# A change to a kernel

A Trainium2 kernel in Tile. Each change is traced through the code before it is run; then its result is given, and at the end why.

## The inputs

From the reference program:

~~~python
D_MODEL = 1024
BATCH = 1
SEQ = 256
DEPTH = 2
GRID_W = 64
CTX_LEN = 256
EPS = 1e-6
N_MOD = 9
MIX_W = D_MODEL
POOL_W = MIX_W // 4
GLA_W = MIX_W // 4
ATT_W = MIX_W // 4
FNET_W = MIX_W - POOL_W - GLA_W - ATT_W
POOL_WINDOWS = (2, 4, 8, 16)
POOL_GW = POOL_W // len(POOL_WINDOWS)
GLA_HEADS = 4
GLA_DV = GLA_W // GLA_HEADS
GLA_DK = GLA_DV // 2
GLA_RANK = 16
GLA_TAU = 16.0
GLA_CHUNK = 64
ATT_HD = 64
ATT_QH = ATT_W // ATT_HD
ATT_KVH = 2
ATT_GROUP = ATT_QH // ATT_KVH
ROPE_FREQS = ATT_HD // 4
ROPE_THETA = 10000.0
Q_BLOCK = 128
FNET_HEADS = 4
FNET_HD = FNET_W // FNET_HEADS
D_FF = 2816
PROJ_SIZES = (POOL_W,
              GLA_HEADS * GLA_DK, GLA_HEADS * GLA_DK, GLA_W, GLA_RANK, GLA_RANK, GLA_W,
              ATT_QH * ATT_HD, ATT_KVH * ATT_HD, ATT_KVH * ATT_HD,
              FNET_W)
D_IN = sum(PROJ_SIZES)
kernel_name = 'hybrid_parallel_group_diffusion_block'
_drawn_inputs = setup_inputs
def setup_inputs(seed: int = 0) -> dict:
    key = jax.random.key(seed)
    ks = jax.random.split(key, 24)
    f32 = jnp.float32
    L, D = DEPTH, D_MODEL
    def nrm(k, shape, s):
        return jax.random.normal(k, shape, f32) * s
    return {
        'x': nrm(ks[0], (BATCH, SEQ, D), 1.0),
        'c': nrm(ks[1], (BATCH, D), 1.0),
        'ctx': nrm(ks[2], (BATCH, CTX_LEN, D), 1.0),
        'c_ctx': nrm(ks[3], (D,), 1.0),
        'w_mod': nrm(ks[4], (L, D, N_MOD * D), 0.5 * D ** -0.5),
        'b_mod': nrm(ks[5], (L, N_MOD * D), 0.01),
        'norm_g': 1.0 + nrm(ks[6], (L, 3, D), 0.02),
        'ffn_wg': nrm(ks[7], (L, 2, D, D_FF), D ** -0.5),
        'ffn_wu': nrm(ks[8], (L, 2, D, D_FF), D ** -0.5),
        'ffn_wd': nrm(ks[9], (L, 2, D_FF, D), D_FF ** -0.5),
        'w_in': nrm(ks[10], (L, D, D_IN), D ** -0.5),
        'w_out': nrm(ks[11], (L, MIX_W, D), MIX_W ** -0.5),
        'pool_w': nrm(ks[12], (L, len(POOL_WINDOWS), POOL_GW, POOL_GW), POOL_GW ** -0.5),
        'pool_scale': 1.0 + nrm(ks[13], (L, POOL_W), 0.1),
        'gla_wa': nrm(ks[14], (L, 2, GLA_RANK, GLA_HEADS * GLA_DK), GLA_RANK ** -0.5),
        'gla_ba': nrm(ks[15], (L, 2, GLA_HEADS * GLA_DK), 0.1),
        'gla_norm': 1.0 + nrm(ks[16], (L, GLA_DV), 0.02),
        'att_qnorm': 1.0 + nrm(ks[17], (L, ATT_HD), 0.02),
        'att_knorm': 1.0 + nrm(ks[18], (L, ATT_HD), 0.02),
        'fnet_w': nrm(ks[19], (L, FNET_W, FNET_W), FNET_W ** -0.5),
        'final_norm': 1.0 + nrm(ks[20], (D,), 0.02),
    }
def setup_inputs(seed=0):
    import zlib
    import numpy as np
    out = dict(_drawn_inputs(seed))
    spreads = {}
    factors = {'b_mod': 4.073,
     'norm_g': 5.725,
     'pool_scale': 2.929,
     'gla_ba': 8.0,
     'gla_norm': 8.0,
     'att_qnorm': 8.0,
     'att_knorm': 8.0,
     'final_norm': 2.955}
    for name, (base, spread) in spreads.items():
        noise = np.random.default_rng([zlib.crc32(name.encode()), seed]).standard_normal(out[name].shape)
        drawn = base * np.exp(spread * noise) if base else spread * noise
        out[name] = __import__('jax').numpy.asarray(drawn.astype(out[name].dtype))
    for name, factor in factors.items():
        out[name] = (out[name] * factor).astype(out[name].dtype)
    return out
~~~

## The kernel

This version passes the check below. Parts that the changes do not touch are left out, as marked.

~~~python
from contextlib import ExitStack
import numpy as np
import concourse.bass as bass
import concourse.tile as tile
from concourse import mybir
from concourse._compat import with_exitstack
F32 = mybir.dt.float32
F32R = mybir.dt.float32r
U8 = mybir.dt.uint8
AF = mybir.ActivationFunctionType
ALU = mybir.AluOpType
AX = mybir.AxisListType
PSUM = bass.MemoryType.PSUM
P = 128
D = 1024
KB = D // P
NL = 256
T = 512
EPS = 1e-6
DFF = 2816
PARTS = ((0, 8), (8, 8), (16, 6))
LEVELS = (64, 32, 16, 8, 4, 2, 1)
CONST_COLS = (("trif", 128), ("trib", 128), ("strf", 128), ("strb", 128), ("hm", 256))
MIXC = sum(n for _, n in CONST_COLS)
# ... lines 25 to 49 left out
    sc = 1.0 / np.sqrt(256.0 * 64.0)
# ... lines 51 to 67 left out
    lm = np.zeros((P, len(LEVELS), P), np.float32)
# ... lines 69 to 73 left out
def backbone_kernel(ctx: ExitStack, tc: tile.TileContext, a: dict, out: bass.AP):
    nc = tc.nc
    V, A, TE, SY = nc.vector, nc.scalar, nc.tensor, nc.sync
    cpool = ctx.enter_context(tc.tile_pool(name="cpool", bufs=1))
    wpool = ctx.enter_context(tc.tile_pool(name="wpool", bufs=3))
    npool = ctx.enter_context(tc.tile_pool(name="npool", bufs=1))
    ps = ctx.enter_context(tc.tile_pool(name="ps", bufs=1, space=PSUM))
    uid = [0]
    def nm(s):
        uid[0] += 1
        return f"{s}_{uid[0]}"
    DENSE_BANKS = {"mm": (0, 1, 2), "pa": (3, 4), "sc": (5,), "pt": (6,), "aux": (7,)}
    MIXER_BANKS = {"mm": (0, 1), "pa": (2, 3), "sc": (4, 5), "pt": (6,), "aux": (7,)}
    banks = dict(DENSE_BANKS)
    taken = {}
    def bank(tag="mm", lab="b"):
        own = banks[tag]
        taken[tag] = taken.get(tag, -1) + 1
        return ps.tile([P, 512], F32, tag=f"bank{own[taken[tag] % len(own)]}", name=nm(lab), bufs=1)
    GQ = nc.gpsimd
    base = cpool.tile([P, 6 * P], F32, name="base")
# ... lines 95 to 98 left out
    mhalf = cpool.tile([P, 8], F32, name="mhalf")
    V.memset(mhalf, -0.5)
    oneb = cpool.tile([P, 1], F32, name="oneb")
    V.memset(oneb, 1.0)
    xT = cpool.tile([P, KB, T], F32, name="xT")
    modT = [cpool.tile([P, 9, KB, 2], F32, name=f"modT{l}") for l in range(2)]
    gsc = [cpool.tile([P, 3, KB, 2], F32, name=f"gsc{l}") for l in range(2)]
    gate = [cpool.tile([P, 2, KB, 2], F32, name=f"gate{l}") for l in range(2)]
    scc = cpool.tile([P, KB, 2], F32, name="scc")
    vt = [cpool.tile([P, P], F32, name=f"vt{i}") for i in range(2)]
    def conditioning(sp):
        crow = sp.tile([16, P], F32, name="crow")
        SY.dma_start(crow[0:8, :], a["c"].rearrange("o (r q) -> (o r) q", q=P))
        SY.dma_start(crow[8:16, :], a["c_ctx"].rearrange("(r q) -> r q", q=P))
        A.activation(scc[:, 0, 0:1], oneb, AF.Silu)
        pt = bank("aux", lab="pt")
        TE.transpose(pt[:, 0:16], crow, ident[0:16, 0:16])
        A.activation(scc, pt[:, 0:16].rearrange("p (v k) -> p k v", v=2), AF.Silu)
    def small_vectors(sp):
        vrow = [sp.tile([P, P], F32, name=f"vrow{l}") for l in range(2)]
# ... lines 119 to 131 left out
    def load_tokens(sp, tiles):
        n_ = 0
        ss = sp.tile([P, 4], F32, name="ss0")
        junk = sp.tile([P, D], F32, tag="mh", name="junk", bufs=3)
# ... lines 136 to 149 left out
    class First:
        def __init__(self, sp, raws):
            self.sp, self.raws = sp, raws
            self.cp = sp.tile([P, KB, P], F32R, name="cparts")
            V.memset(self.cp.bitcast(F32), 0.0)
            cv = self.cp[:, :, 0:4].rearrange("p k (v h) -> p k v h", h=2)
            A.copy(cv[:, :, :, 0], scc)
            V.tensor_tensor(cv[:, :, :, 1], scc, cv[:, :, :, 0].bitcast(F32), ALU.subtract)
        def load(self, kb):
            raw = self.raws[kb // 2 % 2][:, kb % 2]
            for m in range(2):
                SY.dma_start(raw[:, :, m * P:(m + 1) * P],
                             a["w_mod"][0, :, m * D + kb * P:m * D + (kb + 1) * P].rearrange("(k p) c -> p k c", p=P))
            return raw
        def make(self, kb, raw):
# ... lines 165 to 167 left out
            for q in range(2):
                hi = self.sp.tile([P, 4, 256], F32R, tag="mh", name=nm("mh"), bufs=3)
                lo = self.sp.tile([P, 4, 256], F32R, tag="ml", name=nm("ml"), bufs=3)
# ... lines 171 to 176 left out
            mrow = self.sp.tile([4, 256], F32, tag="mrow", name=nm("mrow"), bufs=2)
# ... lines 178 to 181 left out
            msum = self.sp.tile([P, 2, 2], F32, tag="msum", name=nm("msum"), bufs=2)
# ... lines 183 to 191 left out
    nx = {"raw": 2, "hi": 2}
    def pick(tag, nb, own):
        if own is None:
            turn[tag] += 1
            own = not xtra or turn[tag] % (nb + nx[tag]) < nb
        if own or not xtra:
            return dict(pool=wpool, tag=tag, bufs=nb)
        return dict(pool=xtra[-1], tag="x" + tag, bufs=nx[tag])
    def rawtile(own=None):
        k = pick("raw", 2, own)
        return k.pop("pool").tile([P, 8, 256], F32, name=nm("raw"), **k)
    def wload(src, n, own=None, pin=False):
        raw = rawtile(own)
        ins = SY.dma_start(raw[:, 0:n, 0:src.shape[1]], src.rearrange("(k p) c -> p k c", p=P))
        if pin:
            tc.keep_in_program_order(ins)
        return raw
    def wtiles(own=None):
        k = pick("hi", 3, own)
        pool, tag = k.pop("pool"), k.pop("tag")
        return (pool.tile([P, 8, P], F32R, tag=tag, name=nm("hi"), **k),
                pool.tile([P, 8, P], F32R, tag=tag + "l", name=nm("lo"), **k))
    def wsplit(raw, n, c0, own=None, pin=False):
        hi, lo = wtiles(own)
        i0 = A.copy(hi[:, 0:n, :], raw[:, 0:n, c0:c0 + P])
        i1 = V.tensor_tensor(lo[:, 0:n, :], raw[:, 0:n, c0:c0 + P], hi[:, 0:n, :].bitcast(F32), ALU.subtract)
        if pin:
            tc.keep_in_program_order(i0)
            tc.keep_in_program_order(i1)
        return hi, lo
    def ffn_raw(l, i, kind, f2, own=None, pin=False):
        w = a["ffn_wg" if kind == "g" else "ffn_wu"][l, i]
        return wload(w[:, f2 * 256:f2 * 256 + 256], KB, own, pin)
    def ffn_first(l, i):
        raws = {(k, 0): ffn_raw(l, i, k, 0, True) for k in ("g", "u")}
        return raws, {(k, f): wsplit(raws[k, 0], KB, f * P, True) for k, f in (("g", 0), ("u", 0), ("g", 1))}
    def mix_first(l):
        wi = a["w_in"][l]
        raw_r = wload(wi[:, 768:800], KB, True)
        raw_qk = wload(wi[:, 256:512], KB, True)
        rw = wtiles(True)[0]
        A.copy(rw[:, :, 0:32], raw_r[:, :, 0:32])
        V.tensor_tensor(rw[:, :, 32:64], raw_r[:, :, 0:32], rw[:, :, 0:32].bitcast(F32), ALU.subtract)
        return rw, [wsplit(raw_qk, KB, c, True) for c in (0, P)]
    def mm3(o, whl, ahl, kbs, n, tok0=0, first=True, last=True, k0=0):
        wh, wl = whl
        ah, al = ahl
        for q, kb in enumerate(kbs):
            st = first and q == 0
            sp_ = last and q == len(kbs) - 1
            mh = ah[:, k0 + kb, tok0:tok0 + n]
            TE.matmul(o, wh[:, kb, :], mh, start=st, stop=False)
            TE.matmul(o, wh[:, kb, :], al[:, k0 + kb, tok0:tok0 + n], start=False, stop=False)
            TE.matmul(o, wl[:, kb, :], mh, start=False, stop=sp_)
    def mod_finish(l, m0, m1, nv=2):
        for m in range(m0, m1):
            if m in (1, 4, 7):
                g = m // 3
                V.scalar_tensor_tensor(gsc[l][:, g, :, 0:nv], modT[l][:, m, :, 0:nv], 1.0,
                                       vt[l][:, 72 + 8 * g:80 + 8 * g, None].broadcast_to((P, KB, nv)),
                                       op0=ALU.add, op1=ALU.mult)
            if m in (2, 8):
                V.tensor_scalar_mul(gate[l][:, m // 6, :, 0:nv], modT[l][:, m, :, 0:nv], 0.5)
    class Mods:
        def __init__(self, pool, l, m0, m1):
            self.pool, self.l, self.m0, self.m1 = pool, l, m0, m1
            self.red = pool.tile([P, 9, 2, 32], F32, tag=f"red{m0}", name=nm("red"))
            self.steps = self._steps()
        def nvec(self, m):
            return 1 if self.l == 1 and m >= 5 else 2
        def _steps(self):
            l = self.l
            for m in range(self.m0, self.m1):
                nv = self.nvec(m)
                acc = [self.pool.tile([P, D], F32, tag=f"acc{v}", name=nm("acc")) for v in range(nv)]
                for kb in range(KB):
                    wm = self.pool.tile([P, D], F32, tag="wmb", name=nm("wmb"), bufs=2)
# ... lines 269 to 279 left out
                for v in range(nv):
                    tr = self.pool.tile([P, D], F32, tag="tr", name=nm("tr"))
# ... lines 282 to 298 left out
            yield
        def run(self, n=1):
            for _ in range(n):
                if next(self.steps, "end") == "end":
                    return False
            return True
    def rsqrt(out, ps, tmp, scale):
        n = out.shape[-1]
        V.tensor_scalar(tmp, ps, scale, EPS, op0=ALU.mult, op1=ALU.add)
        nc.gpsimd.tensor_tensor(out, tmp, mhalf[:, 0:n], ALU.pow)
    class Stats:
        def __init__(self, S):
            self.S, self.n = S, len(S) * NL
            self.acc = npool.tile([P, T], F32, tag="ssacc", name=nm("ssacc"))
            self.sq = None
            self.pb = {}
            self.rr = {}
        def add(self, kb, s=None):
# ... lines 317 to 320 left out
            if kb < KB - 1:
                sq = npool.tile([P, T], F32, tag="sq", name=nm("sq"))
# ... lines 323 to 325 left out
            if self.sq is None:
                self.sq = npool.tile([P, T], F32, tag="sqz", name=nm("sqz"))
            A.activation(self.sq[:, c], xT[:, kb, c], AF.Square)
        def fin(self, s, bc=True):
            pt = bank("sc", lab="ss")
            for k in range(2):
                c = slice((2 * s + k) * P, (2 * s + k + 1) * P)
                TE.matmul(pt[:, k:k + 1], self.acc[:, c], ones[:, 0:1], start=True, stop=False)
                TE.matmul(pt[:, k:k + 1], self.sq[:, c], ones[:, 0:1], start=False, stop=True)
            self.spread(s, pt[:, 0:2], bc)
        def spread(self, s, ss, bc=True, pb=None):
            ms = npool.tile([P, 2], F32, tag="ms", name=nm("ms"), bufs=2)
            rr = npool.tile([P, 2], F32, tag="rr", name=nm("rr"), bufs=2)
            rsqrt(rr, ss, ms, 1.0 / D)
            self.rr[s] = rr
            if not bc:
                return
            pb = bank(("pt", "aux")[s], lab="pb")[:, 0:NL] if pb is None else pb[:, s * NL:(s + 1) * NL]
            for k in range(2):
                TE.matmul(pb[:, k * P:(k + 1) * P], rr[:, k:k + 1].broadcast_to((P, P)), ident, start=True, stop=True)
            self.pb[s] = pb
    def adaln_kb(st, l, g, msh, xhl, s, kb):
        xh, xl = xhl
        c = slice(s * NL, (s + 1) * NL)
        tt = npool.tile([P, NL], F32, tag="tt", name=nm("tt"), bufs=3)
        V.scalar_tensor_tensor(tt, xT[:, kb, c], gsc[l][:, g, kb, s:s + 1], st.pb[s],
                               op0=ALU.mult, op1=ALU.mult)
        sh = modT[l][:, msh, kb, s:s + 1]
        A.activation(xh[:, kb, c], tt, AF.Identity, bias=sh)
        V.scalar_tensor_tensor(xl[:, kb, c], tt, sh, xh[:, kb, c].bitcast(F32), op0=ALU.add, op1=ALU.subtract)
    def xtiles():
        return tuple(npool.tile([P, KB, T], F32R, tag=x, name=nm(x)) for x in ("xh", "xl"))
    def adaln(st, l, g, msh):
        xhl = xtiles()
        for s in st.S:
            for kb in range(KB):
                adaln_kb(st, l, g, msh, xhl, s, kb)
        return xhl
    def residual(o, m, gt, s):
        c = slice(s * NL, (s + 1) * NL)
        V.scalar_tensor_tensor(xT[:, m, c], o[:, c], gt[:, m, s:s + 1], xT[:, m, c], op0=ALU.mult, op1=ALU.add)
    def down(m_raw, nk, order, yhl, gt, S, new, bg=(), nxt=None, done=lambda m: None):
        n = len(S) * NL
        for mp in range(0, KB, 2):
            last = mp == KB - 2 and new is not None
            rd = m_raw(mp, False if last else None)
            if not last:
                for j in range(2):
                    m = mp + j
                    po = bank(("mm", "pa")[j], lab="po")
                    mm3(po[:, 0:n], wsplit(rd, nk, j * P), yhl, order, n)
                    for s in S:
                        residual(po, m, gt, s)
                    if new is not None:
                        new.add(m)
                        done(m)
                    for f in bg:
                        f()
                continue
            ws = [wsplit(rd, nk, j * P, False) for j in range(2)]
            if nxt:
                ahead.append(nxt())
            pos = [bank(("mm", "pa")[j], lab="po") for j in range(2)]
            for s in S:
                for j in range(2):
                    mm3(pos[j][:, s * NL:(s + 1) * NL], ws[j], yhl, order, NL, tok0=s * NL)
                    residual(pos[j], mp + j, gt, s)
                    new.add(mp + j, s)
                    done(mp + j)
                new.fin(s, bc=new.bc)
    def group_kb(outs, ahl, kb, c, low=True):
        ah, al = ahl
        for o, (wh, wl) in outs:
            TE.matmul(o[:, c], wh[:, kb, :], ah[:, kb, c], start=(kb == 0), stop=False)
            TE.matmul(o[:, c], wh[:, kb, :], al[:, kb, c], start=False, stop=False)
            if low:
                TE.matmul(o[:, c], wl[:, kb, :], ah[:, kb, c], start=False, stop=(kb == KB - 1))
    def group(outs, ahl, S):
        for s in S:
            for kb in range(KB):
                group_kb(outs, ahl, kb, slice(s * NL, (s + 1) * NL))
    def half_ffn(l, i, S, st, mods_at=None, done=None, nxt=None):
# ... lines 408 to 411 left out
        with tc.tile_pool(name=nm("ffn"), bufs=2) as fp:
# ... lines 413 to 415 left out
            if ahead:
                raws, first3 = ahead.pop()
            def chunk(kind, f, own=None):
                if (kind, f) in early:
                    return early.pop((kind, f))
                key = kind, f // 2
                if key not in raws:
                    raws[key] = ffn_raw(l, i, kind, f // 2, own)
                return wsplit(raws[key], KB, (f % 2) * P, own, pin=own is False or boot and f < 2)
            def pbank(kind):
                return bank("mm" if kind == "g" else "pa", lab="p" + kind)
            def hidden():
                return (fp.tile([P, 8, T], F32R, tag="hh", name=nm("hh"), bufs=1),
                        fp.tile([P, 8, T], F32R, tag="hl", name=nm("hl"), bufs=1))
            if st is None:
                big = [fp.tile([P, 4 * D], F32, tag=x, name=nm("big"), bufs=1) for x in ("hh", "hl")]
                with tc.tile_pool(name="start", bufs=1) as sp:
# ... lines 433 to 480 left out
            mp_ = tc.tile_pool(name=nm("mods"), bufs=1)
            bga, bgb, flush = mods_at(mp_.__enter__()) if mods_at else ((), (), lambda: None)
            for f0, nf in PARTS:
                hh, hl = hidden()
                for j in range(nf):
# ... lines 486 to 493 left out
                    sg = fp.tile([P, T], F32, tag="sg", name=nm("sg"))
                    hf = fp.tile([P, T], F32, tag="hf", name=nm("hf"))
# ... lines 496 to 501 left out
                if f0 + nf == DFF // P:
                    new = Stats(S)
                    new.bc = done is None
                    flush()
                def rdn(mp, own):
                    return wload(a["ffn_wd"][l, i][f0 * P:(f0 + nf) * P, mp * P:(mp + 2) * P], nf, own)
                down(rdn, nf, range(nf), (hh, hl), gate[l][:, i], S, new, bgb, nxt, done or (lambda m: None))
# ... lines 509 to 512 left out
    def mixer(l, st):
        co = l == 0
        NQ = T if co else NL
        S = (0, 1) if co else (0,)
        TL = (0, 1, 2, 3) if co else (0, 1)
        NT = len(TL)
        xhl = xh, xl = adaln(st, l, 1, 3)
        wi = a["w_in"][l]
        ms = ExitStack()
        def pool_(name):
            return ms.enter_context(tc.tile_pool(name=nm(name), bufs=1))
        fp, pp, ap_, gp = pool_("fnet"), pool_("pool"), pool_("att"), pool_("gp")
        mix = gp.tile([P, MIXC], F32, name=nm("mix"))
# ... lines 526 to 530 left out
        lm = gp.tile([P, len(LEVELS) * P], U8, name=nm("lm"))
        lf = gp.tile([P, 2, T], F32, tag="E", name=nm("lf"), bufs=2)
# ... lines 533 to 535 left out
        rows = gp.tile([P, 3, 64], F32, name=nm("rows"))
        for k, nme in enumerate(("gla_norm", "att_qnorm", "att_knorm")):
            SY.dma_start(rows[:, k, :], a[nme][l][None, :].broadcast_to((P, 64)))
        rT = gp.tile([65, T], F32, tag="E", name=nm("rT"), bufs=2)
        waug = gp.tile([65, 256], F32, name=nm("waug"))
# ... lines 541 to 545 left out
        SY.dma_start(waug[64:65, :], a["gla_ba"][l:l + 1].rearrange("o d c -> o (d c)"))
        def proj_fm(raw, c0, dst_cb, n=T):
            o = bank(lab="pfm")
            mm3(o[:, 0:n], wsplit(raw, KB, c0), xhl, range(KB), n)
            dst_cb(o)
        def proj_tm(raw, dst_cb, tiles):
            ws = []
            for j in range(2):
                hi, lo = wtiles()
                hi = hi.rearrange("p k c -> p (k c)").rearrange("p (k c) -> p k c", c=256)
                lo = lo.rearrange("p k c -> p (k c)").rearrange("p (k c) -> p k c", c=256)
                A.copy(hi, raw[:, 4 * j:4 * j + 4, :])
                V.tensor_tensor(lo, raw[:, 4 * j:4 * j + 4, :], hi.bitcast(F32), ALU.subtract)
                ws.append((hi, lo))
            for t in tiles:
                o = bank(lab="ptm")
                oo = o[:, 0:256]
                ts = slice(t * P, (t + 1) * P)
                for kb in range(KB):
                    wh, wl = ws[kb // 4]
                    k = kb % 4
                    TE.matmul(oo, xh[:, kb, ts], wh[:, k, :], start=(kb == 0), stop=False)
                    TE.matmul(oo, xh[:, kb, ts], wl[:, k, :], start=False, stop=False)
                    TE.matmul(oo, xl[:, kb, ts], wh[:, k, :], start=False, stop=(kb == KB - 1))
                dst_cb(t, o)
                yield
        qk = gp.tile([P, 2, T], F32, name=nm("qk"))
        q_, k_ = qk[:, 0], qk[:, 1]
# ... lines 574 to 586 left out
        A.mul(q_[:, 0:NQ], pre[0][0][:, 0:NQ], 32.0 ** -0.5)
        A.copy(k_, pre[1][0])
        gt = []
        for t2 in range(2):
            pz = bank("pa", lab="pz")
            for k in range(2):
                t = 2 * t2 + k
                TE.matmul(pz[:, k * 256:k * 256 + 256], rT[:, t * P:(t + 1) * P], waug, start=True, stop=True)
            e = gp.tile([P, 2, 256], F32, tag="AT", name=nm("e"), bufs=4)
            ef = e.rearrange("p t c -> p (t c)")
# ... lines 597 to 599 left out
            V.scalar_tensor_tensor(ef, pz, 0.0, ef, op0=ALU.min, op1=ALU.subtract)
            gt.append(e)
        def gtile(t, d):
            return gt[t // 2][:, t % 2, d * P:(d + 1) * P]
        bfb = gp.tile([P, 2, T], F32, name=nm("bfb"))
# ... lines 605 to 610 left out
        dec = gp.tile([P, 2, 4], F32, name=nm("dec"))
# ... lines 612 to 616 left out
        ktm = gp.tile([P, 4, P], F32, tag="og", name=nm("ktm"))
        A.copy(ktm.rearrange("p t c -> p (t c)"), pk)
        ORD = ((2, 3, 0), (3, 2, 1))
        Sst = [[None] * 3 for _ in range(2)]
        kxs = []
        for d in range(2):
# ... lines 623 to 626 left out
            kx = gp.tile([P, 3, P], F32, tag="kx", name=nm("kx"), bufs=2)
# ... lines 628 to 631 left out
        v_ = gp.tile([P, 4, 256], F32, name=nm("v"))
        def states(d):
            for k, t in enumerate(ORD[d]):
                pu = bank(lab="pus")
                TE.matmul(pu[:, 0:256], kxs[d][:, k], v_[:, t, :], start=True, stop=True)
                sn = gp.tile([P, 256], F32, tag=f"S{d}{k}", name=nm("S"))
                V.tensor_tensor(sn, pu[:, 0:256], cm["hm"], ALU.mult)
                if k:
                    V.scalar_tensor_tensor(sn, Sst[d][k - 1], dec[:, d, t:t + 1], sn, op0=ALU.mult, op1=ALU.add)
                Sst[d][k] = sn
        rope = ap_.tile([P, 2, 2, 64], F32, name=nm("rope"))
        SY.dma_start(rope.rearrange("p a t d -> p (a t d)"), a["k_rope"])
        vK = ap_.tile([P, 4, P], F32, name=nm("vK"))
        xqk = ap_.tile([P, 4, 6, 64], F32, name=nm("xqk"))
        qkT = ap_.tile([P, 3, T], F32, name=nm("qkT"))
        msq = ap_.tile([P, 4, 2, 6], F32, name=nm("msq"))
        def prep(t, o, h0, nh):
            x = xqk[:, t, h0:h0 + nh]
            ov = o[:, 0:nh * 64].rearrange("p (h d) -> p h d", d=64)
            sq = ap_.tile([P, 4, 64], F32, tag="t1", name=nm("sq"), bufs=2)[:, 0:nh]
            if h0 == 0:
                A.copy(x.rearrange("p (b g) d -> p g b d", b=2), ov.rearrange("p (g b) d -> p g b d", b=2))
            else:
                A.copy(x, ov)
            A.activation(sq, x, AF.Square)
            m0, m1 = msq[:, t, 0, h0:h0 + nh], msq[:, t, 1, h0:h0 + nh]
            V.tensor_reduce(m0, sq, axis=AX.X, op=ALU.add)
            rsqrt(m1, m0, m0, 1.0 / 64)
            V.tensor_tensor(x, x, m1[:, :, None].broadcast_to((P, nh, 64)), ALU.mult)
            gr = rows[:, 1 if h0 == 0 else 2, None, :].broadcast_to((P, nh, 64))
            V.tensor_tensor(x, x, gr, ALU.mult)
            if t < 2:
                t1 = ap_.tile([P, 4, 64], F32, tag="t1", name=nm("t1"), bufs=2)[:, 0:nh]
                tv = t1.rearrange("p h (x f d) -> p h x f d", x=2, f=2)
                xv = x.rearrange("p h (x f d) -> p h x f d", x=2, f=2)
                sv = rope[:, 1, t].rearrange("p (x f d) -> p x f d", x=2, f=2)
                for f in range(2):
                    V.tensor_tensor(tv[:, :, :, f], xv[:, :, :, 1 - f],
                                    sv[:, None, :, f].broadcast_to((P, nh, 2, 16)), ALU.mult)
                V.tensor_tensor(x, x, rope[:, 0, t, None, :].broadcast_to((P, nh, 64)), ALU.mult)
                V.tensor_tensor(x, x, t1, ALU.add)
            nb = nh // 2
            pt = bank("pt", lab="ptq")
            for b in range(nb):
                TE.transpose(pt[:, b * P:(b + 1) * P],
                             x[:, 2 * b:2 * b + 2].rearrange("p h d -> p (h d)"), ident)
            A.copy(qkT[:, h0 // 2:h0 // 2 + nb, t * P:(t + 1) * P],
                   pt[:, 0:nb * P].rearrange("p (b q) -> p b q", q=P))
        def kv_cb(t, o):
            prep(t, o, 4, 2)
            A.copy(vK[:, t, :], o[:, P:256])
        AT = {}
        def scores(kt, qt, merge):
            for h0 in (0, 2):
                pas = [bank("pa", lab="pa") for _ in range(2)]
                for t in TL:
                    c = slice(t * P, (t + 1) * P)
                    for h, pa in enumerate(pas, h0):
                        hp = slice(32 * h, 32 * h + 32)
                        TE.matmul(pa[:, c], kt[hp, c], qt[hp, c], start=True, stop=True, tile_position=(32 * h, 0))
                for h, pa in enumerate(pas, h0):
                    merge(h, pa)
                yield
        def level_operands(li):
            s = LEVELS[li]
            E = gp.tile([P, 2, T], F32, tag="E", name=nm("E"), bufs=2)
            qt, kt = E[:, 0], E[:, 1]
            def vw(x):
                return x[:, 0:NQ].rearrange("p (b h s) -> p b h s", h=2, s=s)
            nb = NQ // (2 * s)
            F, B, Q, K = vw(bf), vw(bb), vw(qt), vw(kt)
            fm = F[:, :, 0, s - 1:s].broadcast_to((P, nb, s))
            bm = B[:, :, 1, 0:1].broadcast_to((P, nb, s))
            V.tensor_tensor(Q[:, :, 1], F[:, :, 1], fm, ALU.subtract)
            V.tensor_tensor(Q[:, :, 0], B[:, :, 0], bm, ALU.subtract)
            if s > 1:
                V.tensor_tensor(K[:, :, 0], fm, F[:, :, 0], ALU.subtract)
                V.tensor_tensor(K[:, :, 1], bm, B[:, :, 1], ALU.subtract)
                A.activation(E[:, :, 0:NQ], E[:, :, 0:NQ], AF.Exp, scale=1.0 / 16)
                V.tensor_tensor(E[:, :, 0:NQ], E[:, :, 0:NQ], qk[:, :, 0:NQ], ALU.mult)
            else:
                A.activation(qt[:, 0:NQ], qt[:, 0:NQ], AF.Exp, scale=1.0 / 16)
                V.tensor_tensor(qt[:, 0:NQ], qt[:, 0:NQ], q_[:, 0:NQ], ALU.mult)
                kt = k_
            return kt, qt
        def levels():
            for h in range(4):
                AT[h] = gp.tile([P, 4, P], F32, tag="AT", name=nm("AT"), bufs=4)
            ops = level_operands(0)
            yield from scores(k_, q_, lambda h, pa: A.mul(AT[h][:, 0:NT].rearrange("p t q -> p (t q)"), pa[:, 0:NQ], 2.0))
            for li in range(len(LEVELS)):
                kt, qt = ops
                if li + 1 < len(LEVELS):
                    ops = level_operands(li + 1)
                mk = lm[:, li * P:(li + 1) * P][:, None, :].broadcast_to((P, NT, P))
                yield from scores(kt, qt, lambda h, pa, mk=mk: V.copy_predicated(
                    AT[h][:, 0:NT], mk, pa[:, 0:NQ].rearrange("p (t q) -> p t q", q=P)))
            yield from outputs()
        prev = {0: ((0, 1), (1, 2)), 1: ((0, 2), (1, 1)), 2: ((1, 0),), 3: ((0, 0),)}
        mg = gp.tile([P, 4, 2, 4], F32, name=nm("mg"))
        def outputs():
            qe = gp.tile([P, 2, T], F32, tag="E", name=nm("qe"), bufs=2)
            A.activation(qe[:, :, 0:NQ], bfb[:, :, 0:NQ], AF.Exp, scale=1.0 / 16)
            for d in range(2):
                V.tensor_tensor(qe[:, d, 0:NQ], qe[:, d, 0:NQ], q_[:, 0:NQ], ALU.mult)
            og = og_[0]
            for t in TL:
                c = slice(t * P, (t + 1) * P)
                po = bank("pa", lab="pog")
                for k, (d, si) in enumerate(prev[t]):
                    TE.matmul(po[:, 0:256], qe[:, d, c], Sst[d][si], start=(k == 0), stop=False)
                for h in range(4):
                    TE.matmul(po[:, h * 64:h * 64 + 64], AT[h][:, t, :], v_[:, t, h * 64:(h + 1) * 64],
                              start=False, stop=(h == 3))
                pov = po[:, 0:256].rearrange("p (h d) -> p h d", d=64)
                if t % 2:
                    sq = ap_.tile([P, 4, 64], F32, tag="t1", name=nm("sq"), bufs=2)
                else:
                    sq = gp.tile([P, 4, 64], F32, tag="kx", name=nm("sq"), bufs=2)
                A.activation(sq, pov, AF.Square)
                V.tensor_reduce(mg[:, t, 0], sq, axis=AX.X, op=ALU.add)
                rsqrt(mg[:, t, 1], mg[:, t, 0], mg[:, t, 0], 1.0 / 64)
                V.tensor_tensor(sq, pov, mg[:, t, 1, :, None].broadcast_to((P, 4, 64)), ALU.mult)
                V.tensor_tensor(sq, sq, og[:, t].rearrange("p (h d) -> p h d", d=64), ALU.mult)
                to_fm(sq.rearrange("p h d -> p (h d)"), 2, t)
                yield
        yatt = xqk[:, :, 0:4].rearrange("p t h d -> p t (h d)")
        def softmax(sc, nn):
            mx = ap_.tile([P, 4], F32, tag="mx", name=nm("mx"), bufs=4)
            V.tensor_reduce(mx[:, 0:1], sc[:, 0:nn], axis=AX.X, op=ALU.max)
            V.tensor_scalar_mul(mx[:, 1:2], mx[:, 0:1], -0.125)
            pr = ap_.tile([P, T], F32, tag="pr", name=nm("pr"), bufs=2)
            A.activation(pr[:, 0:nn], sc[:, 0:nn], AF.Exp, bias=mx[:, 1:2], scale=0.125, accum_out=mx[:, 2:3])
            V.reciprocal(mx[:, 3:4], mx[:, 2:3])
            V.tensor_scalar_mul(pr[:, 0:nn], pr[:, 0:nn], mx[:, 3:4])
            return pr
        def tile_heads(t):
            k0, nk = (0, 4) if t < 2 else (2, 2)
            nn = nk * P
            pTs = {}
            for b in range(2):
                scs = [bank("sc", lab="sc") for _ in range(2)]
                for g in range(2):
                    hp = slice(64 * g, 64 * g + 64)
                    TE.matmul(scs[g][:, 0:nn], qkT[hp, b, t * P:(t + 1) * P], qkT[hp, 2, k0 * P:T],
                              start=True, stop=True, tile_position=(64 * g, 0))
                prs = [softmax(scs[g], nn) for g in range(2)]
                for g in range(2):
                    pt = bank("pt", lab="pt")
                    for k in range(nk):
                        TE.transpose(pt[:, k * P:(k + 1) * P], prs[g][:, k * P:(k + 1) * P], ident)
                    pT = pTs[g, b] = ap_.tile([P, T], F32, tag="pT", name=nm("pT"), bufs=4)
                    A.copy(pT[:, 0:nn], pt[:, 0:nn])
                yield
            pv = bank("aux", lab="pv")
            for g in range(2):
                for k in range(nk):
                    for b in range(2):
                        TE.matmul(pv[64 * b:64 * b + 64, g * P:(g + 1) * P], vK[:, k0 + k, 64 * g:64 * g + 64],
                                  pTs[g, b][:, k * P:(k + 1) * P], start=(k == 0), stop=(k == nk - 1),
                                  tile_position=(0, 64 * b))
            A.copy(yatt[:, t], pv[:, 0:256])
        def y_heads(t):
            yh, yl = ysplit_tiles()
            c = slice(t * P, (t + 1) * P)
            src = yatt[:, t].rearrange("p (g q) -> p g q", g=2)
            A.copy(yh[:, 4:6, c], src)
            V.tensor_tensor(yl[:, 4:6, c], src, yh[:, 4:6, c].bitcast(F32), ALU.subtract)
        def run(g):
            for _ in g:
                pass
        def drive(*streams):
            st_ = [[0, n, g] for g, n in streams]
            while st_:
                e = min(st_, key=lambda e: (e[0] + 0.5) / e[1])
                e[0] += 1
                if next(e[2], "end") == "end":
                    st_.remove(e)
        banks.update(MIXER_BANKS)
        run(proj_tm(wload(wi[:, 1312:1568], KB), kv_cb, range(4)))
        run(proj_tm(wload(wi[:, 1056:1312], KB), lambda t, o: prep(t, o, 0, 4), TL))
        later = []
        def att_units():
            for t in TL:
                yield from tile_heads(t)
                if yhl:
                    while later:
                        y_heads(later.pop(0))
                later.append(t)
                yield
        PADW = 272
        up = pp.tile([P, 2, 2, PADW], F32, name=nm("up"))
        u_ = fp.tile([P, 4, 256], F32, name=nm("u"))
        og_ = []
        def dense():
            yield from proj_tm(wload(wi[:, 512:768], KB), lambda t, o: A.copy(v_[:, t, :], o[:, 0:256]), range(4))
            for d in range(2):
                states(d)
                yield
            og = gp.tile([P, 4, 256], F32, tag="og", name=nm("og"))
            og_.append(og)
            yield from proj_tm(wload(wi[:, 800:1056], KB), lambda t, o: A.activation(og[:, t, :], o[:, 0:256], AF.Silu), TL)
            V.tensor_tensor(og[:, 0:NT].rearrange("p t (h d) -> p (t h) d", d=64),
                            og[:, 0:NT].rearrange("p t (h d) -> p (t h) d", d=64),
                            rows[:, 0, None, :].broadcast_to((P, 4 * NT, 64)), ALU.mult)
            yield from proj_tm(wload(wi[:, 1568:1824], KB), lambda t, o: A.copy(u_[:, t, :], o[:, 0:256]), TL)
            V.memset(up.rearrange("p a b c -> p (a b) c")[:, :, 0:8], 0.0)
            V.memset(up.rearrange("p a b c -> p (a b) c")[:, :, 264:272], 0.0)
            raw = wload(wi[:, 0:256], KB)
            for j in range(2):
                proj_fm(raw, j * P, lambda o, j=j: A.copy(up[:, j, 0:len(S), 8:264],
                                                          o[:, 0:NQ].rearrange("p (s c) -> p s c", c=NL)), n=NQ)
                yield
            yield from fnet()
            yield from pool()
        yhl = []
        def ysplit_tiles():
            if not yhl:
                yhl.extend(npool.tile([P, KB, T], F32R, tag=x, name=nm("y")) for x in ("xh", "xl"))
            return yhl
        def to_fm(src, blk0, t):
            yh, yl = ysplit_tiles()
            turn["y"] += 1
            pt = bank(("aux", "sc", "pt")[turn["y"] % 3], lab="pty")
            c = slice(t * P, (t + 1) * P)
            for j in range(2):
                TE.transpose(pt[:, j * P:(j + 1) * P], src[:, j * P:(j + 1) * P], ident)
            pv = pt[:, 0:256].rearrange("p (j q) -> p j q", j=2)
            A.copy(yh[:, blk0:blk0 + 2, c], pv)
            V.tensor_tensor(yl[:, blk0:blk0 + 2, c], pv, yh[:, blk0:blk0 + 2, c].bitcast(F32), ALU.subtract)
        def ysplit(blk, src, c=slice(0, NQ)):
            yh, yl = ysplit_tiles()
            A.copy(yh[:, blk, c], src)
            V.tensor_tensor(yl[:, blk, c], src, yh[:, blk, c].bitcast(F32), ALU.subtract)
        def pool():
            inv = pp.tile([P, 2, NL], F32, name=nm("inv"))
            SY.dma_start(inv.rearrange("p a c -> p (a c)"), a["k_inv"])
            pw = pp.tile([P, 2, P], F32, name=nm("pw"))
            V.memset(pw, 0.0)
            for g in range(4):
                hf = slice(64 * (g % 2), 64 * (g % 2) + 64)
                SY.dma_start(pw[hf, g // 2, hf], a["pool_w"][l, g])
            Z = slice(0, len(S))
            lo_, hi_, al_ = slice(0, 64), slice(64, P), slice(0, P)
            for j in range(2):
                sa = pp.tile([P, 2, PADW], F32, tag="sa", name=nm("sa"))
                sb = pp.tile([P, 2, PADW], F32, tag="sb", name=nm("sb"))
                def addsh(o, i, pr, r0, r1, d0, d1):
                    V.tensor_tensor(o[pr, Z, r0:r1], i[pr, Z, r0 + d0:r1 + d0], i[pr, Z, r0 + d1:r1 + d1], ALU.add)
                addsh(sa, up[:, j], al_, 1, 272, -1, 0)
                if j == 0:
                    addsh(sb, sa, hi_, 2, 271, -1, 1)
                else:
                    addsh(sb, sa, al_, 2, 271, -1, 1)
                    addsh(sa, sb, al_, 4, 269, -2, 2)
                    addsh(sb, sa, hi_, 8, 264, -4, 4)
                ml = pp.tile([P, 2, NL], F32, tag="ml", name=nm("ml"))
                iv = inv[:, j, None, :].broadcast_to((P, len(S), NL))
                for pr, src in ((lo_, sa), (hi_, sb)):
                    V.tensor_tensor(ml[pr, Z], src[pr, Z, 8:264], iv[pr], ALU.mult)
                V.tensor_tensor(ml[:, Z], ml[:, Z], up[:, j, Z, 8:264], ALU.subtract)
                py = bank(lab="pyp")
                TE.matmul(py[:, 0:NQ], pw[:, j, :], ml[:, Z].rearrange("p s c -> p (s c)"), start=True, stop=True)
                scl = vt[1][:, 96 + 2 * l + j:97 + 2 * l + j]
                yh, yl = yhl
                A.mul(yh[:, j, 0:NQ], py[:, 0:NQ], scl)
                V.scalar_tensor_tensor(yl[:, j, 0:NQ], py[:, 0:NQ], scl, yh[:, j, 0:NQ].bitcast(F32),
                                       op0=ALU.mult, op1=ALU.subtract)
                yield
        def fnet():
            dn = fp.tile([P, 2, 256], F32, name=nm("dn"))
            SY.dma_start(dn.rearrange("p t c -> p (t c)"), a["k_dft"][:, 0:512])
            df = fp.tile([P, 2, 512], F32, tag="ab", name=nm("df"))
            dd = df[:, 0, 0:256].rearrange("p (z c) -> p z c", z=2)
            fw = df[:, 1].rearrange("p (k c) -> p k c", k=2)
            SY.dma_start(df[:, 0, 0:256], a["k_dft"][:, 512:768])
            SY.dma_start(fw, a["fnet_w"][l].rearrange("(k p) c -> p k c", p=P))
            wz = fp.tile([P, 2, 2, 256], F32, name=nm("wz"))
            for z in range(2):
                pw_ = bank(lab="pwz")
                for k in range(2):
                    TE.matmul(pw_[:, k * 256:(k + 1) * 256], dd[:, z, :], fw[:, k, :], start=True, stop=True)
                A.copy(wz[:, z].rearrange("p k c -> p (k c)"), pw_)
            yield
            ab = fp.tile([P, 2, 2, 256], F32, tag="ab", name=nm("ab"))
            for s in S:
                pa = bank(lab="pab")
                for fb in range(2):
                    for t in range(2):
                        TE.matmul(pa[:, fb * 256:(fb + 1) * 256], u_[:, 2 * s + t, fb * P:(fb + 1) * P], dn[:, t, :],
                                  start=(t == 0), stop=(t == 1))
                A.copy(ab[:, s].rearrange("p f c -> p (f c)"), pa)
                yield
                for m in range(2):
                    py = bank(lab="pyf")
                    for z, c in ((0, slice(0, 129)), (1, slice(129, 256))):
                        for fb in range(2):
                            TE.matmul(py[:, c], wz[:, z, fb, m * P:(m + 1) * P], ab[:, s, fb, c],
                                      start=(fb == 0), stop=(fb == 1))
                    both = pp.tile([P, 2, PADW], F32, tag=("sa", "sb")[m], name=nm("yy"))
                    yy, y2 = both[:, 0, 0:NL], both[:, 1, 0:127]
                    A.copy(y2, py[:, 129:256])
                    A.copy(yy[:, 0:129:128], py[:, 0:129:128])
                    V.tensor_tensor(yy[:, 1:128], py[:, 1:128], y2, ALU.add)
                    V.tensor_tensor(yy[:, 255:128:-1], py[:, 1:128], y2, ALU.subtract)
                    ysplit(6 + m, yy, slice(s * NL, (s + 1) * NL))
                    yield
        steps = 4 + 2 + 2 * NT + 2 + 1 + 3 * len(S) + 2
        drive((levels(), 16 + NT), (att_units(), 3 * NT), (dense(), steps))
        yh, yl = yhl
        for t in later:
            y_heads(t)
        banks.update(DENSE_BANKS)
        ms.close()
        new = Stats(S)
        new.bc = True
        with tc.tile_pool(name=nm("wout"), bufs=1) as xp:
            xtra.append(xp)
            turn.update(hi=-1)
            down(lambda mp, own: wload(a["w_out"][l][:, mp * P:(mp + 2) * P], KB, mp < 4), KB, (0, 1, 6, 7, 4, 5, 2, 3),
                 (yh, yl), modT[l][:, 5], S, new, nxt=lambda: ffn_first(l, 1))
            xtra.pop()
        return new
    def background(ra, rb, *jobs):
        def at(pool):
            q = [Mods(pool, *j) for j in jobs]
            def f(n):
                acc = [0.0]
                def g():
                    acc[0] += n
                    while acc[0] >= 1:
                        acc[0] -= 1
                        while q and not q[0].run():
                            q.pop(0)
                return g
            return [f(ra)], [f(rb)], f(1000)
# ... lines 968 to 990 left out
    with tc.tile_pool(name="fin", bufs=1) as fp:
        for hf in range(2):
            for t in range(2):
                o = fp.tile([P, 512], F32, name=nm("o"))
# ... lines 995 to 999 left out
_INS = ['x', 'c', 'ctx', 'c_ctx', 'w_mod', 'b_mod', 'norm_g', 'ffn_wg', 'ffn_wu', 'ffn_wd', 'w_in', 'w_out',
        'pool_w', 'pool_scale', 'gla_wa', 'gla_ba', 'gla_norm', 'att_qnorm', 'att_knorm', 'fnet_w', 'final_norm']
_OUTS = [((1, 256, 1024), 'float32')]
def kernel(**inputs):
# ... lines 1004 to 1009 left out
    for name, v in feed.items():
        arrays[f"in_{name}_dram"] = v
        args[name] = nc.dram_tensor(f"in_{name}_dram", v.shape, mybir.dt.from_np(v.dtype), kind="ExternalInput").ap()
    outs = [nc.dram_tensor(f"out_{i}_dram", shape, mybir.dt.from_np(np.dtype(dt)), kind="ExternalOutput").ap()
# ... lines 1014 to 1019 left out
~~~

## The check

Each version is built for the chip and then run in the instruction-level simulator with its race detector on. The run must end, and the outputs must be finite and agree with the reference within bounds. A version can fail by a data race, a semaphore race, a deadlock, NaN or inf, wrong values, a read of memory that it has not written, or a refusal by the build. The simulator fills memory that was never written with NaN and refuses most reads of bytes that still belong to an earlier tile. Tile gives a tile its slot at its first write; tiles of one tag take their slots in the order in which the code first writes them, while other ready work may be reordered; a deadlock over slots is found when the kernel is built.

## Change 1, to the kernel above

~~~diff
--- before.py
+++ after.py
@@ -82,7 +82,7 @@
     def nm(s):
         uid[0] += 1
         return f"{s}_{uid[0]}"
-    DENSE_BANKS = {"mm": (0, 1, 2), "pa": (3, 4), "sc": (5,), "pt": (6,), "aux": (7,)}
+    DENSE_BANKS = {"mm": (4, 0, 1), "pa": (5, 2), "sc": (3,), "pt": (6,), "aux": (7,)}
     MIXER_BANKS = {"mm": (0, 1), "pa": (2, 3), "sc": (4, 5), "pt": (6,), "aux": (7,)}
     banks = dict(DENSE_BANKS)
     taken = {}
@@ -684,13 +684,18 @@
         def scores(kt, qt, merge):
             for h0 in (0, 2):
                 pas = [bank("pa", lab="pa") for _ in range(2)]
+                first = True
                 for t in TL:
                     c = slice(t * P, (t + 1) * P)
-                    for h, pa in enumerate(pas, h0):
-                        hp = slice(32 * h, 32 * h + 32)
-                        TE.matmul(pa[:, c], kt[hp, c], qt[hp, c], start=True, stop=True, tile_position=(32 * h, 0))
-                for h, pa in enumerate(pas, h0):
-                    merge(h, pa)
+                    for b in (1, 0):
+                        hp = slice(32 * (h0 + b), 32 * (h0 + b) + 32)
+                        ins = TE.matmul(pas[b][:, c], kt[hp, c], qt[hp, c], start=True, stop=True,
+                                        tile_position=(32 * (h0 + b), 0))
+                        if not first:
+                            tc.keep_in_program_order(ins)
+                        first = False
+                for b in range(2):
+                    merge(AT[h0 + b][:, 0:NT], pas[b][:, 0:NQ].rearrange("p (t q) -> p t q", q=P))
                 yield
         def level_operands(li):
             s = LEVELS[li]
@@ -718,15 +723,13 @@
             for h in range(4):
                 AT[h] = gp.tile([P, 4, P], F32, tag="AT", name=nm("AT"), bufs=4)
             ops = level_operands(0)
-            yield from scores(k_, q_, lambda h, pa: A.mul(AT[h][:, 0:NT].rearrange("p t q -> p (t q)"), pa[:, 0:NQ], 2.0))
+            yield from scores(k_, q_, lambda o, pa: A.mul(o, pa, 2.0))
             for li in range(len(LEVELS)):
                 kt, qt = ops
                 if li + 1 < len(LEVELS):
                     ops = level_operands(li + 1)
                 mk = lm[:, li * P:(li + 1) * P][:, None, :].broadcast_to((P, NT, P))
-                yield from scores(kt, qt, lambda h, pa, mk=mk: V.copy_predicated(
-                    AT[h][:, 0:NT], mk, pa[:, 0:NQ].rearrange("p (t q) -> p t q", q=P)))
-            yield from outputs()
+                yield from scores(kt, qt, lambda o, pa, mk=mk: V.copy_predicated(o, mk, pa))
         prev = {0: ((0, 1), (1, 2)), 1: ((0, 2), (1, 1)), 2: ((1, 0),), 3: ((0, 0),)}
         mg = gp.tile([P, 4, 2, 4], F32, name=nm("mg"))
         def outputs():
@@ -771,10 +774,12 @@
             pTs = {}
             for b in range(2):
                 scs = [bank("sc", lab="sc") for _ in range(2)]
-                for g in range(2):
+                for g in (1, 0):
                     hp = slice(64 * g, 64 * g + 64)
-                    TE.matmul(scs[g][:, 0:nn], qkT[hp, b, t * P:(t + 1) * P], qkT[hp, 2, k0 * P:T],
-                              start=True, stop=True, tile_position=(64 * g, 0))
+                    ins = TE.matmul(scs[g][:, 0:nn], qkT[hp, b, t * P:(t + 1) * P], qkT[hp, 2, k0 * P:T],
+                                    start=True, stop=True, tile_position=(64 * g, 0))
+                    if not g:
+                        tc.keep_in_program_order(ins)
                 prs = [softmax(scs[g], nn) for g in range(2)]
                 for g in range(2):
                     pt = bank("pt", lab="pt")
@@ -784,12 +789,16 @@
                     A.copy(pT[:, 0:nn], pt[:, 0:nn])
                 yield
             pv = bank("aux", lab="pv")
-            for g in range(2):
+            first = True
+            for g in (1, 0):
                 for k in range(nk):
-                    for b in range(2):
-                        TE.matmul(pv[64 * b:64 * b + 64, g * P:(g + 1) * P], vK[:, k0 + k, 64 * g:64 * g + 64],
-                                  pTs[g, b][:, k * P:(k + 1) * P], start=(k == 0), stop=(k == nk - 1),
-                                  tile_position=(0, 64 * b))
+                    for b in (1, 0):
+                        ins = TE.matmul(pv[64 * b:64 * b + 64, g * P:(g + 1) * P], vK[:, k0 + k, 64 * g:64 * g + 64],
+                                        pTs[g, b][:, k * P:(k + 1) * P], start=(k == 0), stop=(k == nk - 1),
+                                        tile_position=(0, 64 * b))
+                        if not first:
+                            tc.keep_in_program_order(ins)
+                        first = False
             A.copy(yatt[:, t], pv[:, 0:256])
         def y_heads(t):
             yh, yl = ysplit_tiles()
@@ -807,24 +816,27 @@
                 e[0] += 1
                 if next(e[2], "end") == "end":
                     st_.remove(e)
-        banks.update(MIXER_BANKS)
-        run(proj_tm(wload(wi[:, 1312:1568], KB), kv_cb, range(4)))
-        run(proj_tm(wload(wi[:, 1056:1312], KB), lambda t, o: prep(t, o, 0, 4), TL))
-        later = []
         def att_units():
+            for _ in range(3 * NT // 2):
+                yield
             for t in TL:
                 yield from tile_heads(t)
-                if yhl:
-                    while later:
-                        y_heads(later.pop(0))
-                later.append(t)
                 yield
         PADW = 272
         up = pp.tile([P, 2, 2, PADW], F32, name=nm("up"))
         u_ = fp.tile([P, 4, 256], F32, name=nm("u"))
         og_ = []
         def dense():
+            yield from proj_tm(wload(wi[:, 1312:1568], KB), kv_cb, range(4))
+            yield from proj_tm(wload(wi[:, 1056:1312], KB), lambda t, o: prep(t, o, 0, 4), TL)
             yield from proj_tm(wload(wi[:, 512:768], KB), lambda t, o: A.copy(v_[:, t, :], o[:, 0:256]), range(4))
+            V.memset(up.rearrange("p a b c -> p (a b) c")[:, :, 0:8], 0.0)
+            V.memset(up.rearrange("p a b c -> p (a b) c")[:, :, 264:272], 0.0)
+            raw = wload(wi[:, 0:256], KB)
+            for j in range(2):
+                proj_fm(raw, j * P, lambda o, j=j: A.copy(up[:, j, 0:len(S), 8:264],
+                                                          o[:, 0:NQ].rearrange("p (s c) -> p s c", c=NL)), n=NQ)
+                yield
             for d in range(2):
                 states(d)
                 yield
@@ -835,15 +847,6 @@
                             og[:, 0:NT].rearrange("p t (h d) -> p (t h) d", d=64),
                             rows[:, 0, None, :].broadcast_to((P, 4 * NT, 64)), ALU.mult)
             yield from proj_tm(wload(wi[:, 1568:1824], KB), lambda t, o: A.copy(u_[:, t, :], o[:, 0:256]), TL)
-            V.memset(up.rearrange("p a b c -> p (a b) c")[:, :, 0:8], 0.0)
-            V.memset(up.rearrange("p a b c -> p (a b) c")[:, :, 264:272], 0.0)
-            raw = wload(wi[:, 0:256], KB)
-            for j in range(2):
-                proj_fm(raw, j * P, lambda o, j=j: A.copy(up[:, j, 0:len(S), 8:264],
-                                                          o[:, 0:NQ].rearrange("p (s c) -> p s c", c=NL)), n=NQ)
-                yield
-            yield from fnet()
-            yield from pool()
         yhl = []
         def ysplit_tiles():
             if not yhl:
@@ -936,19 +939,25 @@
                     V.tensor_tensor(yy[:, 255:128:-1], py[:, 1:128], y2, ALU.subtract)
                     ysplit(6 + m, yy, slice(s * NL, (s + 1) * NL))
                     yield
-        steps = 4 + 2 + 2 * NT + 2 + 1 + 3 * len(S) + 2
-        drive((levels(), 16 + NT), (att_units(), 3 * NT), (dense(), steps))
+        banks.update(MIXER_BANKS)
+        fz = fnet()
+        drive((levels(), 16), (att_units(), 9 * NT // 2), (dense(), 12 + 3 * NT))
+        next(fz)
+        ysplit_tiles()
+        for t in TL:
+            y_heads(t)
+        run(pool())
+        drive((outputs(), NT), (fz, 3 * len(S) + 1))
         yh, yl = yhl
-        for t in later:
-            y_heads(t)
         banks.update(DENSE_BANKS)
+        taken.clear()
         ms.close()
         new = Stats(S)
         new.bc = True
         with tc.tile_pool(name=nm("wout"), bufs=1) as xp:
             xtra.append(xp)
             turn.update(hi=-1)
-            down(lambda mp, own: wload(a["w_out"][l][:, mp * P:(mp + 2) * P], KB, mp < 4), KB, (0, 1, 6, 7, 4, 5, 2, 3),
+            down(lambda mp, own: wload(a["w_out"][l][:, mp * P:(mp + 2) * P], KB, mp < 4), KB, (4, 5, 0, 1, 2, 3, 6, 7),
                  (yh, yl), modT[l][:, 5], S, new, nxt=lambda: ffn_first(l, 1))
             xtra.pop()
         return new
~~~

### Trace

1. The hunks, in order.
- `DENSE_BANKS`: mm → banks 4,0,1; pa → 5,2; sc → 3.
- `scores`: heads issued b = 1, 0; `keep_in_program_order` on all but the first matmul; `merge` takes `AT[h0+b][:, 0:NT]` and a [P, NT, 128] PSUM view.
- `levels`: lambdas adapted; `yield from outputs()` removed.
- `tile_heads`: score matmuls g = 1, 0, pinned; `pv` matmuls g and b reversed, pinned.
- The two `run(proj_tm(...))` for kv and q move into `dense()`; `att_units` gains `3 * NT // 2` idle yields and loses `later`.
- `dense()`: the `up` projection moves ahead of `states`; `fnet()` and `pool()` leave.
- Tail: new drive weights, `next(fz)`, `y_heads`, `run(pool())`, second drive of `outputs()` and `fz`, `taken.clear()`, new k order for `w_out`.

2. Does `tile_heads` get traced before the `prep` calls that write `qkT` and `vK`? `drive` picks the least `(e[0] + 0.5) / e[1]`. Each `next` on `dense` emits one `proj_tm` tile through the kv, q and v projections.
Layer 0, NT = 4: att weight 18 with 6 idle yields, dense weight 24. Att call 7 (e0 = 6, key 6.5/18 = 0.361) is the first `tile_heads(0)` step. Dense keys below 0.361: e0 + 0.5 < 8.67, so e0 = 0..8, nine calls: kv t0..3, q t0..3, v t0. All of `qkT[:, 0:3]` and `vK` are written first.

3. Layer 1, NT = 2: att weight 9 with 3 idle yields, dense weight 18. Att call 4 has key 3.5/9 = 0.389. Dense keys below: e0 + 0.5 < 7, e0 = 0..6, seven calls: kv t0..3, q t0..1, v t0. Reads `qkT[hp, b, 0:128]` and `qkT[hp, 2, 0:T]` follow their writers. The trace order holds in both layers.

4. Weights against step counts. `levels`: 8 calls of `scores` × 2 yields = 16. Att: 6 + 3·4 = 18, and 3 + 3·2 = 9. Dense: 4 + NT + 4 + 2 + 2 + NT + NT = 12 + 3·NT. `drive` drops a stream only on "end", so every stream is exhausted. `fnet` yields 1 + 3·len(S); `next(fz)` takes the first and the second drive finishes the rest.

5. `yatt` aliases `xqk[:, :, 0:4]`. `A.copy(yatt[:, t], pv[:, 0:256])` must follow q `prep(t)`, whose last read of `x` is the transpose. By steps 2 and 3 all q preps are traced before any `tile_heads`, and `xqk` is one tile with tracked accesses. `y_heads(t)` runs after the drive, once every `yatt[:, t]` for t in TL is written.

6. Slot cycle over `xh`/`xl`? The y tiles share tags "xh", "xl" in `npool`, bufs=1, and get their slot at the first write, in `y_heads(0)`, after release of the adaln tiles. The readers of `xhl` in `dense()` (`proj_tm`, `proj_fm`) are traced earlier and need nothing from y. `to_fm`, `ysplit` and `pool` all come after. `yh, yl = yhl` inside `pool` finds the list filled by `ysplit_tiles()`.

7. Other tags.
- "E", bufs=2: `qe` is now first written after all levels; the level-5 tile is released by its score matmuls, traced earlier.
- "og": `og` waits on `ktm`, whose readers (the `kx` lines) are left out but precede `dense`; `og` still follows `states`.
- "kx", bufs=2: `sq` in `outputs` follows `states`, the last readers of `kxs`.
- "t1", bufs=2: only `prep` during the first drive, each call finishing with `sq` and `t1` before its end; `outputs` later.
- "ab", bufs=1: `df` is read fully before the first yield, `ab` is written after it.
- "sa"/"sb", bufs=1: `run(pool())` completes before the first `both`; each `both` is written and read within one step.
- "raw"/"hi": `proj_tm` holds two hi and two lo tiles across yields, but `levels` and `att_units` load no weights.

8. PSUM tiles across yields in the mixer. Under `MIXER_BANKS` the kv and q projections use mm (0,1) and `prep` uses pt (6), now interleaved with `tile_heads` on pt and `scores` on pa (2,3). Each bank tile is written and read before the yield: `o` by `dst_cb`, `pt` by `A.copy`, `pas` by `merge`, `scs` by `softmax`, `pv` by the `yatt` copy. In the second drive `outputs` holds pa only, while `to_fm` rotates aux, sc, pt and `fnet` uses mm. No step leaves a bank held.

9. Reversed first writes against slot order. `pas[0]`, `pas[1]` come from consecutive `taken` values over two banks, so their tags differ; likewise `scs` on banks 4 and 5. Each tag sees its tiles written in code order. The pins put `pas[1]` ahead of `pas[0]` on TensorE, which is also trace order, and each slot waits only on readers traced earlier. The pins add no backward edge.

10. Row tiles: heads h0+1 and h0 sit in different row groups and write different banks, as do g = 1, 0 of `scs`. The Trainium skill, "PSUM — Partial Sum Buffer", forbids different row tiles only on one bank at once. The same bank next taking another row tile is a new tile, granted after `merge` read the old one.

11. Accumulation in `pv`. That page states that a first matmul clears written-bits over the bank on the quadrants it writes, leaving data. Order for t = 0: g=1, k=0: b=1 starts on partitions 64–127, b=0 on 0–63; k=1..3 accumulate on columns 128:256. Then g=0, k=0 starts again, clearing bits of a finished group whose data stays; k=1..3 accumulate on 0:128. The pins keep this order. For nk = 2 (t = 2, 3) the pattern is the same.

12. Shapes in `merge`: output [P, NT, 128], PSUM view [P, NT, 128] with NQ = NT·128 (512, 256); `A.mul` is ScalarE reading PSUM, `copy_predicated` has the operands it had before with one PSUM input.

13. `up`: the memsets and the copies into `8:264` for `0:len(S)` precede `pool`, which reads `Z` only. `Sst`, `og_[0]`, `v_` and `u_` are complete before the second drive. The new order (4,5,0,1,2,3,6,7) holds all eight blocks, written by `y_heads`, `pool`, `to_fm(…, 2, t)` and `ysplit(6 + m)`; it changes only the summation order.

14. Dense banks: mm {4,0,1}, pa {5,2}, sc {3}, pt {6}, aux {7} are disjoint with the old counts 3, 2, 1, 1, 1, so within a dense phase this is a renaming. After `taken.clear()` the first `po` are banks 4 and 5, last held by `to_fm` tiles already read. Across phases `st.pb` lives on 6 and 7, unchanged. The printed pre-mix lines (`pz` on pa) now run under dense banks 5, 2 and are read before the drive. Lines 574 to 631 and the boot part of `half_ffn` are partly left out and are not guessed at.

15. Space: no tile is added; tags and bufs are the same, and the pools live for the whole mixer.

16. Weighing: no read precedes its writer, no slot cycle appears, and accumulation groups stay separate. The riskiest new access is the first `tile_heads(0)` read of `qkT`, closed by the idle yields `range(3 * NT // 2)` with the weights `9 * NT // 2` and `12 + 3 * NT`, which leave one dense step of margin past the last q projection in each layer. A slot deadlock from the pins combined with scheduler reordering is the remaining possibility, not shown by any printed line. The version is expected to pass.

Verdict before the run: it passes the check (chance of passing: 80 in 100).

### Result

The version passed the check. It also gave the right result on a Trainium2 chip.

## Why change 1 passed

A near version failed with a data race:

~~~text
PsumBankConflict: PSUM bank conflict (core 0): PE WRITE(pa_1683_10796) and the earlier PE WRITE(pa_1683_10796) both use PSUM bank 5, partitions 0-31, and nothing orders them: the earlier instruction is PE instruction #6683 and engine PE is only synchronized with PE instructions through #6672. PSUM collision: two Tensor Engine matmuls from different row tiles (stationary operands at SBUF partitions 32 and 96, tiling mode 32x128) write the same PSUM bank quadrant (partitions 0-127 and 0-127) without ordering. The PE array runs different row tiles of one tiling mode concurrently; on trn2 this is NRT error 1004 (PSUM_COLLISION) at 4 or more fp32 columns per matmul and silently wrong sums at 1-2  [cut]
~~~

From that version to this one (the hunks that bear on the fault; 5 others are left out):

~~~diff
--- before.py
+++ after.py
@@ -683,22 +683,18 @@
         AT = {}
         def scores(kt, qt, merge):
-            nf = 4 // NT
-            for h0 in range(0, 4, 2 * nf):
+            for h0 in (0, 2):
                 pas = [bank("pa", lab="pa") for _ in range(2)]
                 first = True
-                for f in range(nf):
-                    for t in TL:
-                        c = slice(t * P, (t + 1) * P)
-                        o = slice(f * NQ + t * P, f * NQ + (t + 1) * P)
-                        for b in (1, 0):
-                            h = h0 + 2 * f + b
-                            hp = slice(32 * h, 32 * h + 32)
-                            ins = TE.matmul(pas[b][:, o], kt[hp, c], qt[hp, c], start=True, stop=True,
-                                            tile_position=(32 * h, 0))
-                            if not first:
-                                tc.keep_in_program_order(ins)
-                            first = False
+                for t in TL:
+                    c = slice(t * P, (t + 1) * P)
+                    for b in (1, 0):
+                        hp = slice(32 * (h0 + b), 32 * (h0 + b) + 32)
+                        ins = TE.matmul(pas[b][:, c], kt[hp, c], qt[hp, c], start=True, stop=True,
+                                        tile_position=(32 * (h0 + b), 0))
+                        if not first:
+                            tc.keep_in_program_order(ins)
+                        first = False
                 for b in range(2):
-                    merge(AT[b][:, h0 // 2:h0 // 2 + nf, 0:NT], pas[b].rearrange("p (f t q) -> p f t q", f=nf, q=P))
+                    merge(AT[h0 + b][:, 0:NT], pas[b][:, 0:NQ].rearrange("p (t q) -> p t q", q=P))
                 yield
         def level_operands(li):
~~~

The place most open to breakage is `scores`, where matmuls from different row tiles run on TensorE. The rule comes from the Trainium skill, "PSUM — Partial Sum Buffer": different row tiles cannot use one bank at the same time, and software must order them. The message states the same rule.

In the passing version each PSUM tile takes one head: `TE.matmul(pas[b][:, c], kt[hp, c], ...)` with `hp` starting at `32 * (h0 + b)`. For one `h0`, `pas[1]` sees one row tile and `pas[0]` another, in separate banks. The next `h0` draws fresh tiles through `bank("pa", lab="pa")`, which get their slots only after `merge` has read the old ones.

The near version packed heads with `nf = 4 // NT`. At NT = 4, nf is 1 and each PSUM tile still takes one head. At NT = 2, nf is 2, and `h = h0 + 2 * f + b` sends heads 1 and 3 into `pas[1]`, at columns 0:256 and 256:512. Their stationary operands start at partitions 32 and 96, the pair the message names, both writing the one tile `pa_1683_10796`. Disjoint columns of a bank do not separate them. `tc.keep_in_program_order(ins)` stood in that version too, and the conflict was still raised, so the pin is not the protection.

The trace in hindsight. Step 10 decided it: each head pair writes different banks, and a bank takes another row tile only as a new tile after `merge`. Steps 2 and 3 recount correctly (nine and seven dense calls before the first `tile_heads(0)` step). Clauses of steps 8 and 14 are false but harmless. Step 8 has the kv and q projections interleaved with `tile_heads`; by steps 2 and 3 all of them are traced before it. Step 14 says that banks 4 and 5 were last held by `to_fm` tiles; in layer 1 `outputs` calls `to_fm` only twice and its bank rotates over three tags, so at most one of the two banks was, and the other was last held by a `scs` tile that `softmax` had read. Step 16 ranked the `qkT` read as riskiest; the near version failed on the row-tile question of step 10 instead. The result settles step 16's doubt about a slot deadlock from the pins. The "og" and "kx" items of step 7, step 6 on the readers of `xhl`, and step 14 on the lines before the drive and the boot part of `half_ffn`, rested on left-out lines.

To carry over. When a change reorders or repacks matmuls that carry a row `tile_position`, list for every value of the loop bounds (here NT = 4 and NT = 2) which row tiles write each PSUM tile. Two row tiles of one tiling mode that write the same PSUM bank quadrant without ordering conflict even on disjoint columns, and `keep_in_program_order` did not prevent it here.
